# A change to a kernel

A Trainium2 kernel in raw Bass. Each change is traced through the code before it is run; then its result is given, and at the end why.

## The inputs

From the reference program:

~~~python
D_MODEL = 1024
BATCH = 1
SEQ = 1024
DEPTH = 2
DEC_BATCH = 8
DEC_SEQ = 4
PAST_LEN = 4096
PAGE_SIZE = 128
N_EVEN = (DEPTH + 1) // 2
N_ODD = DEPTH // 2
D_A = D_MODEL // 2
CONV_A = 3
D_B = D_MODEL // 2
B_HEADS = 8
B_HEAD_DIM = D_B // B_HEADS
CONV_B = 4
LRU_C = 8.0
D_C = D_MODEL // 2
CONV_C = 31
MLA_HEADS = 8
QK_NOPE = 64
QK_ROPE = 32
V_DIM = D_MODEL // (2 * MLA_HEADS)
Q_RANK = 3 * D_MODEL // 8
KV_RANK = D_MODEL // 4
ROPE_THETA = 10000.0
ATTN_SCALE = (QK_NOPE + QK_ROPE) ** -0.5
Q_BLOCK = 128
N_EXPERTS = 16
N_GROUPS = 4
EXPERTS_PER_GROUP = N_EXPERTS // N_GROUPS
TOP_K = 2
D_EXPERT = D_MODEL // 2
MOE_BLOCK = 128
ALPHA = (2 * DEPTH) ** 0.25
BETA = (8 * DEPTH) ** -0.25
EVEN_IN = 3 * D_A + 2 * D_B
ODD_IN = 2 * D_C + Q_RANK + KV_RANK + QK_ROPE
MIX_OUT_EVEN = D_A + D_B
MIX_OUT_ODD = D_C + MLA_HEADS * V_DIM
kernel_name = 'hybrid_conv_rglru_conformer_mla_moe_step'
~~~

The reference program's inputs, by name, type and shape:

~~~text
x_prompt: float32 [1, 1024, 1024]
x_sample: float32 [8, 4, 1024]
state_conv_a: float32 [1, 8, 2, 512]
state_conv_b: float32 [1, 8, 3, 512]
state_rglru_h: float32 [1, 8, 512]
state_conv_c: float32 [1, 8, 30, 512]
cache_ckv: float32 [320, 1, 128, 256]
cache_kpe: float32 [320, 1, 128, 32]
page_table: int32 [8, 32]
w_in_even: float32 [1, 1024, 2560]
conv_a_w: float32 [1, 3, 512]
conv_b_w: float32 [1, 4, 512]
conv_b_b: float32 [1, 512]
lru_wa: float32 [1, 8, 64, 64]
lru_ba: float32 [1, 512]
lru_wx: float32 [1, 8, 64, 64]
lru_bx: float32 [1, 512]
lru_lambda: float32 [1, 512]
w_out_even: float32 [1, 1024, 1024]
w_in_odd: float32 [1, 1024, 1696]
conv_c_w: float32 [1, 31, 512]
conv_c_b: float32 [1, 512]
ln_c_g: float32 [1, 512]
ln_c_b: float32 [1, 512]
q_norm_g: float32 [1, 384]
w_q_b: float32 [1, 384, 768]
kv_norm_g: float32 [1, 256]
w_uk: float32 [1, 256, 8, 64]
w_uv: float32 [1, 256, 8, 64]
w_out_odd: float32 [1, 1024, 1024]
ln_mix_g: float32 [2, 1024]
ln_mix_b: float32 [2, 1024]
ln_ffn_g: float32 [2, 1024]
ln_ffn_b: float32 [2, 1024]
w_router: float32 [1024, 16]
b_router: float32 [16]
w_exp_in: float32 [2, 16, 1024, 1024]
w_exp_out: float32 [2, 16, 512, 1024]
~~~

## The kernel

This version passes the check below. Parts that the changes do not touch are left out, as marked.

~~~python
import contextlib
import numpy as np
import concourse.bass as bass
from concourse import mybir
from concourse.alu_op_type import AluOpType as ALU
F32 = mybir.dt.float32
I32 = mybir.dt.int32
U32 = mybir.dt.uint32
ACT = mybir.ActivationFunctionType
AX = mybir.AxisListType
P = 128
D = 1024
KD = D // P
PROMPT, SEQS, STEP = 1024, 8, 4
SAMPLE = SEQS * STEP
TOK = PROMPT + SAMPLE
NT = 9
TOKP = NT * P
# ... lines 19 to 21 left out
NC, CW = 3, TOK // 3
TAIL = PROMPT - 2 * CW
ALPHA = 4.0 ** 0.25
EXPERTS, GROUPS, PER_GROUP = 16, 4, 4
# ... lines 26 to 33 left out
QS = HEADS * STEP
# ... lines 35 to 46 left out
class Steps:
    def __init__(self, eng, sem, apart=None):
        self.eng, self.sem, self.base, self.n, self.apart = eng, sem, 0, 0, apart
    def __call__(self, ins):
        ins.then_inc(self.sem, 1)
        self.n += 1
        self.eng.wait_ge(self.sem, self.base + self.n)
        if self.apart is not None:
            self.eng.sem_inc(self.apart, 1)
# ... lines 56 to 62 left out
def build(nc, io):
    ctx = contextlib.ExitStack()
    with ctx:
        sems = {}
        def sem(name):
            if name not in sems:
                sems[name] = ctx.enter_context(nc.semaphore(name))
            return sems[name]
        def keep(name, shape, dt=F32):
            return ctx.enter_context(nc.sbuf_tensor(name, shape, dt))
        def phase(stack):
            return lambda name, shape, dt=F32: stack.enter_context(nc.sbuf_tensor(name, shape, dt))
        PS = ctx.enter_context(nc.psum_tensor("PS", [P, 8, 512], F32))
        xT = keep("xT", [P, KD, TOKP])
        yT = keep("yT", [P, KD, TOKP])
        cst = keep("cst", [P, C_N])
        ident, ones, tri = cst[:, C_ID:C_ID + P], cst[:, C_ONE:C_ONE + P], cst[:, C_TRI:C_TRI + P]
        wr = keep("wr", [P, KD, QS])
        brt = keep("brt", [P, EXPERTS])
# ... lines 82 to 92 left out
        wo = keep("wo", [P, KD, D])
        with contextlib.ExitStack() as st:
            sb = phase(st)
            W5 = sb("W5", [P, 5, KD, P])
            evp = sb("evp", [P, 4, EV_N])
            s8 = sb("s8", [P, 8, 4])
            lruw = sb("lruw", [P, 2, P])
# ... lines 100 to 118 left out
        with contextlib.ExitStack() as st:
# ... lines 120 to 126 left out
            rtmp = sb("rtmp", [P, CW])
# ... lines 128 to 132 left out
            with contextlib.ExitStack() as st2:
                sb = phase(st2)
                W4 = sb("W4", [P, 4, KD, P])
# ... lines 136 to 150 left out
        with contextlib.ExitStack() as st:
            sb = phase(st)
            kv1 = sb("kv1", [P, KD, TOKP])
# ... lines 154 to 172 left out
        with contextlib.ExitStack() as st:
            sb = phase(st)
            yst = sb("yst", [P, 3, KD, P])
# ... lines 176 to 178 left out
            xts = sb("xts", [P, KD, P])
# ... lines 180 to 199 left out
            w1 = [xT[:, :, 0:2 * F_EXP], yT[:, :, 0:2 * F_EXP], wo]
# ... lines 201 to 206 left out
            ex0 = yst[:, 0, :, :].rearrange("p a b -> p (a b)")
            dg = ex0[:, 0:6 * P].rearrange("p (s k c) -> p s k c", s=3, k=2)
            alphas = ex0[:, 6 * P:7 * P]
            sg, hb = ex2[:, 0:P], ex2[:, P:2 * P]
            ht = ex2[:, 2 * P:3 * P].rearrange("p (k t) -> p k t", t=GR)
            ysb = [ex0[:, 0:2 * P], ex0[:, 2 * P:4 * P], ex2[:, 3 * P:5 * P], ex2[:, 5 * P:7 * P]]
        xm = [io["xm0"], io["xm1"]]
        yb = io["yb"]
        block = ctx.enter_context(nc.Block())
        def part(eng):
            eng.sem_inc(sem("apart"), 1)
        def smp(x):
            return x[:, PROMPT:TOK].rearrange("p (b t) -> p b t", t=STEP)
        def mul_add(out, x, scalar, acc):
# ... lines 221 to 247 stand in the diff
                for p in range(5):
                    if p == 3:
                        pe.wait_ge(sem("lru_dve"), 2 * g + 1)
                        pe.wait_ge(sem("in_lruw"), g * 64 + 64)
                        for q in range(6):
                            pe.wait_ge(sem("lru_out"), g * 6 + q + 1)
                            nc.tensor.matmul(PS[:, 5 + q % 3, 0:CW], lruw[:, q % 2, :],
                                             ub[:, q // 2 * CW:(q // 2 + 1) * CW], start=True, stop=True
                                             ).then_inc(sem("lru_mm"), 1)
# ... lines 257 to 277 stand in the diff
                ins = AC(dst, PS[:, (3 * p + c) % 5, 0:CW] if src is None else src, fn)
                ins.then_inc(sem("z_out"), 1)
            with act.Fori(0, 4) as g, A.rounds(g, 4, 4):
                act.wait_ge(sem("states_kept"), 1 + g)
                for c in range(NC):
                    act.wait_ge(sem("z_mm"), 1 + g * 15 + 12 + c + 1)
                    if c < 2:
                        take(g, 0, c, cbp[:, 3 + c * CW:3 + (c + 1) * CW], ACT.Copy)
                A(AC(cbp[:, 3 + 2 * CW:3 + PROMPT], PS[:, 2, 0:TAIL], ACT.Copy))
                take(g, 0, 2, cbs[:, :, 3:7], ACT.Copy, PS[:, 2, TAIL:CW].rearrange("p (b t) -> p b t", t=STEP))
                A(AC(cbs[:, :, 0:3], evp[:, g, EV_SB:EV_H0].rearrange("p (b t) -> p b t", t=3), ACT.Copy))
                act.wait_ge(sem("z_out"), g * 15 + 5 + 3)
                part(act)
                A(AC(ub[:, 0:PROMPT], cbp[:, 0:PROMPT], ACT.Identity, bias=evp[:, g, EV_BB:EV_BB + 1], scale=evp[:, g, EV_CB:EV_CB + 1]))
                part(act)
                AC(smp(ub), cbs[:, :, 0:STEP], ACT.Identity, bias=evp[:, g, EV_BB:EV_BB + 1],
                   scale=evp[:, g, EV_CB:EV_CB + 1]).then_inc(sem("lru_act"), 1)
                for p, dst in ((1, zC), (2, zV)):
                    for c in range(NC):
                        act.wait_ge(sem("z_mm"), 1 + g * 15 + 12 + 3 * p + c + 1)
                        take(g, p, c, dst[:, c * CW:(c + 1) * CW], ACT.Copy)
                for q in range(6):
                    act.wait_ge(sem("lru_mm"), 1 + g * 6 + q + 1)
                    part(act)
                    k = EV_BX if q % 2 else EV_BA
                    AC((ii if q % 2 else rr)[:, q // 2 * CW:(q // 2 + 1) * CW], PS[:, 5 + q % 3, 0:CW], ACT.Sigmoid,
                       bias=evp[:, g, k:k + 1]).then_inc(sem("lru_out"), 1)
                act.wait_ge(sem("lru_out"), g * 6 + 3 + 6)
                part(act)
                AC(th[:, :], rr[:, :], ACT.Tanh, scale=s8[:, 7, bass.ds(g, 1)]).then_inc(sem("lru_act"), 1)
                A(AC(aa[:, :], rr[:, :], ACT.Exp, scale=s8[:, 6, bass.ds(g, 1)]))
                for p, dst, fn in ((3, zB, ACT.Copy), (4, zG, ACT.Gelu_apprx_tanh)):
                    for c in range(NC):
                        act.wait_ge(sem("z_mm"), 1 + g * 15 + 12 + 3 * p + c + 1)
                        take(g, p, c, dst[:, c * CW:(c + 1) * CW], fn)
# ... lines 313 to 326 stand in the diff
            dve.wait_ge(sem("lru_act"), 1)
            D(TS(s8[:, 3, :], s8[:, 1, :], 2.0, None, ALU.add))
            D(nc.vector.reciprocal(s8[:, 3, :], s8[:, 3, :]))
            D(TT(s8[:, 3, :], s8[:, 3, :], s8[:, 1, :], ALU.mult))
            D(TT(s8[:, 4, :], s8[:, 3, :], s8[:, 3, :], ALU.mult))
            D(TS(s8[:, 5, :], s8[:, 4, :], 1.0 / 15, 1.0 / 13, ALU.mult, ALU.add))
            for n in (11, 9, 7, 5, 3, 1):
                D(TT(s8[:, 5, :], s8[:, 5, :], s8[:, 4, :], ALU.mult))
                D(TS(s8[:, 5, :], s8[:, 5, :], 1.0 / n, None, ALU.add))
            D(TT(s8[:, 5, :], s8[:, 5, :], s8[:, 3, :], ALU.mult))
            D(TS(s8[:, 2, :], s8[:, 2, :], 0.0, 8.0, ALU.max, ALU.mult))
            D(mul_add(s8[:, 7, :], s8[:, 5, :], 16.0, s8[:, 2, :]))
            D(TS(s8[:, 6, :], s8[:, 7, :], -1.0, None, ALU.mult))
            PR = slice(0, PROMPT)
            with dve.Fori(0, 4) as g, D.rounds(g, 23, 4):
                def col(k):
                    return evp[:, g, k:k + 1]
# ... lines 344 to 351 left out
                D(nc.vector.tensor_copy(cas[:, :, 0:2], evp[:, g, EV_SA:EV_SB].rearrange("p (b t) -> p b t", t=2)))
# ... lines 353 to 357 left out
                    D(mul_add(ua[:, PR], cap[:, k:k + PROMPT], col(EV_CA + k), ua[:, PR]))
                    D(mul_add(smp(ua), cas[:, :, k:k + STEP], col(EV_CA + k), smp(ua)))
                dve.wait_ge(sem("lru_act"), 3 * g + 3)
                D(TS(t1[:, :], th[:, :], 1.0, None, ALU.add))
                D(nc.vector.reciprocal(t1[:, :], t1[:, :]))
                TT(th[:, :], th[:, :], t1[:, :], ALU.mult).then_inc(sem("lru_dve"), 1)
                D(TT(ii[:, :], ii[:, :], ub[:, :], ALU.mult))
                dve.wait_ge(sem("z_out"), g * 15 + 5 + 12)
                D(TT(yT[:, g, 0:TOK], ua[:, :], zB[:, :], ALU.mult))
                dve.wait_ge(sem("lru_act"), 3 * g + 4)
                D(TT(t1[:, :], sq[:, :], ii[:, :], ALU.mult))
                D(TT(h8[:, :], smp(aa)[:, :, 0], evp[:, g, EV_H0:EV_N], ALU.mult))
                D(TT(smp(t1)[:, :, 0], smp(t1)[:, :, 0], h8[:, :], ALU.add))
                D(nc.vector.memset(smp(aa)[:, :, 0], 0.0))
                D(nc.vector.tensor_tensor_scan(hh[:, :], aa[:, :], t1[:, :], 0.0, ALU.mult, ALU.add))
# ... lines 373 to 379 stand in the diff
            with pool.Fori(0, 4) as g, G.rounds(g, 5, 4):
                pool.wait_ge(sem("yb_done"), g + 1)
                G(CP(evo[:, g, 0:2], cap[:, PROMPT:PROMPT + 2]))
                G(CP(evo[:, g, 2:18].rearrange("p (b t) -> p b t", t=2), cas[:, :, STEP:STEP + 2]))
                G(CP(evo[:, g, 18:21], cbp[:, PROMPT:PROMPT + 3]))
                G(CP(evo[:, g, 21:45].rearrange("p (b t) -> p b t", t=3), cbs[:, :, STEP:STEP + 3]))
                G(CP(evo[:, g, 45:46], hh[:, PROMPT - 1:PROMPT]))
                CP(evo[:, g, 46:54], smp(hh)[:, :, STEP - 1]).then_inc(sem("states_kept"), 1)
            pool.wait_ge(sem("states_kept"), 1 + 4)
            pool.dma_start(io["even_states"], evo[:, :, :]).then_inc(sem("out_states"), 16)
            pool.wait_ge(sem("out_states"), 16)
        def rows(t):
            return bass.ds(ORDER[t] * P, P)
        def load_wo(sp, l):
            wout = io["w_out_even" if l == 0 else "w_out_odd"].rearrange("(k p) n -> p k n", p=P)
            for n in range(2):
                sp.dma_start(wo[:, :, n * 512:(n + 1) * 512], wout[:, :, n * 512:(n + 1) * 512]).then_inc(sem("in_wo"), 16)
        def load_ln(sp, name, l):
            sp.dma_start(lng, io[name + "_g"][l, :].partition_broadcast(P)).then_inc(sem("n_in_w"), 16)
            sp.dma_start(lnb, io[name + "_b"][l, :].partition_broadcast(P)).then_inc(sem("n_in_w"), 16)
        def sp_mix(sp, l):
            x = io["xtok"] if l == 0 else io["x1"]
# ... lines 402 to 404 left out
            for s in range(3):
                sp.dma_start(xres[:, s, :], x[rows(s), :]).then_inc(sem(f"n_in_x{s}"), 16)
# ... lines 407 to 413 left out
            for t in range(NT):
                store(t, t % 3)
                if t + 3 < NT:
                    sp.dma_start(xres[:, t % 3, :], x[rows(t + 3), :]).then_inc(sem(f"n_in_x{t % 3}"), 16)
# ... lines 418 to 423 left out
            sp.sem_inc(sem("m_kept"), 1)
            load_ln(sp, "ln_ffn", l)
        def pe_transpose(src):
            for k in range(KD):
# ... lines 428 to 431 left out
        def mix_piece(t, n, ks, first, last, l):
            for k in ks:
                ins = nc.tensor.matmul(PS[:, mix_bank(t) + n, :], yT[:, (k + 4 * l) % KD, rows(t)], wo[:, k, n * 512:(n + 1) * 512],
                                       start=(first and k == ks[0]), stop=(last and k == ks[-1]))
            return ins
        def pe_mix(pe, l):
# ... lines 438 to 441 left out
            def route_partial(t):
                pe.wait_ge(sem("n_tpo"), 1 + 18 * l + t + 1)
                for k in range(KD):
                    g = k % 4
                    ins = nc.tensor.matmul(PS[g * QS:(g + 1) * QS, 6, 0:P], wr[:, k, :], xts[:, k, :], start=(k < 4), stop=(k >= 4))
                ins.then_inc(sem("m_rp"), 1)
            def route(t):
                pe.wait_ge(sem("m_lp"), 9 * l + t + 1)
                pe.wait_ge(sem("m_lg"), 1 + 9 * l + t)
                nc.tensor.matmul(PS[:, 7, 0:EXPERTS], lgp, cst[:, C_FOLD:C_FOLD + EXPERTS], start=True, stop=True).then_inc(sem("m_rm"), 1)
            def small_parts(t):
# ... lines 453 to 455 left out
                for k in range(KD):
                    for n in range(2):
                        g = k % 4
                        ins = nc.tensor.matmul(PS[g * QS:(g + 1) * QS, mix_bank(t) + n, :], yT[:, (k + 4 * l) % KD, PROMPT:TOK], wo[:, k, n * 512:(n + 1) * 512],
                                               start=(k < 4), stop=(k >= 4))
                ins.then_inc(sem("m_part"), 1)
            def small_fold(t):
                pe.wait_ge(sem("m_held"), l + 1)
                for n in range(2):
                    ins = nc.tensor.matmul(PS[:, mix_bank(t) + n, :], cst[:, C_FOLD:C_FOLD + P], held[:, n * 512:(n + 1) * 512], start=True, stop=True)
                ins.then_inc(sem("m_mm"), 1)
            ks = list(range(KD))
            def multiply(t):
                pe.wait_ge(sem("m_ps"), 9 * l + t + 1)
                mix_piece(t, 0, ks[0:2], True, False, l)
                if t > 1:
                    route(t - 2)
                mix_piece(t, 0, ks[2:], False, True, l)
                mix_piece(t, 1, ks[0:4], True, False, l)
                turn(t - 1)
# ... lines 476 to 481 stand in the diff
                early, late = [0, 1, 2, 4, 5, 6], [3, 7]
                for t in range(2):
                    for n in range(2):
                        mix_piece(t, n, early, True, False, l)
                pe.wait_ge(sem("yb_done"), 4)
                for t in range(2):
                    for n in range(2):
                        ins = mix_piece(t, n, late, False, True, l)
                        if t == 1 and n == 0:
                            turn(0)
                    ins.then_inc(sem("m_mm"), 1)
                route_partial(0)
            else:
                multiply(1)
            for t in range(2, SMALL):
                multiply(t)
# ... lines 498 to 544 left out
                act.wait_ge(sem("m_rp"), 9 * l + t + 1)
                part(act)
                nc.scalar.activation(lgp, PS[:, 6, 0:P], ACT.Copy).then_inc(sem("m_lp"), 1)
                act.wait_ge(sem("m_rm"), 9 * l + t + 1)
                part(act)
                nc.scalar.activation(logits[:, t, :], PS[:, 7, 0:EXPERTS], ACT.Copy).then_inc(sem("m_lg"), 1)
                if t == EARLY - 1:
                    act.wait_ge(sem("m_lg"), 1 + 9 * l + t + 1)
                    nc.scalar.activation(rt[0][:, 0:EARLY, :], logits[:, 0:EARLY, :], ACT.Sigmoid).then_inc(sem("r_sig"), 1)
                    nc.scalar.activation(sroot[:, :], epsc[:, :], ACT.Sqrt)
        def moments(dve, D, x):
            for h in range(2):
                D(nc.vector.bn_stats(stat[:, h, :], x[:, h * 512:(h + 1) * 512]))
            part(dve)
            nc.vector.bn_aggr(mv[:, :], stat[:, :, :].rearrange("p a b -> p (a b)")).then_inc(sem("n_var"), 1)
# ... lines 560 to 571 stand in the diff
                nc.vector.scalar_tensor_tensor(halves(sx[:, :]), halves(xres[:, s, :]), ALPHA, PS[:, bank:bank + 2, :], ALU.mult, ALU.add
                                               ).then_inc(sem("m_ps"), 1)
                dve.wait_ge(sem("m_ps"), 9 * l + t + 2 + 1)
                moments(dve, D, sx)
                dve.wait_ge(sem("n_var"), 18 * l + t + 1)
                dve.wait_ge(sem(f"n_out{s}"), 16 + 96 * l + t // 3 * 16)
                if t >= 3:
                    dve.wait_ge(sem("n_tp"), 18 * l + t - 3 + 1)
                part(dve)
                D(nc.vector.scalar_tensor_tensor(xn[:, s, :], sx[:, :], mv[:, 0:1], lng, ALU.subtract, ALU.mult))
                dve.wait_ge(sem("n_sd"), 18 * l + t + 1)
                D(nc.vector.reciprocal(rstd[:, :], sd[:, :]))
                nc.vector.scalar_tensor_tensor(xn[:, s, :], xn[:, s, :], rstd[:, :], lnb, ALU.mult, ALU.add).then_inc(sem("n_ln"), 1)
        def wide(x, n):
            return x.unsqueeze(len(x.shape)).broadcast_to(list(x.shape) + [n])
        def dve_route(dve, D, l, part_of):
# ... lines 588 to 591 left out
            i4 = cst[:, C_IOTA4:C_IOTA4 + 4]
            def select(t0, t1):
                n_t, ts = t1 - t0, slice(t0, t1)
                n_q = n_t * GROUPS
                D(TT(sel[:, ts, :], sc[:, ts, :], brt[:, :].unsqueeze(1).broadcast_to([P, n_t, EXPERTS]), ALU.add))
# ... lines 597 to 620 left out
                return TT(by_expert(tmp)[:, ts, :], A[:, ts, :], wide(cst[:, C_VALID + t0:C_VALID + t1], EXPERTS), ALU.mult)
            if part_of == 0:
                D(TT(later[:, :, :], i4.unsqueeze(2).broadcast_to([P, 4, 4]), i4.unsqueeze(1).broadcast_to([P, 4, 4]), ALU.is_gt))
                D(TS(by_expert(pos), cst[:, C_LANE:C_LANE + NT].unsqueeze(2).broadcast_to([P, NT, EXPERTS]), 1.0, None, ALU.min))
# ... lines 625 to 639 left out
            D(nc.vector.tensor_tensor_scan(ends[:, :], cst[:, C_ONE:C_ONE + EXPERTS], room[:, :], 0.0, ALU.mult, ALU.add))
            D(TT(starts[:, :], ends[:, :], room[:, :], ALU.subtract))
            D(TT(pos[:, :, :], PS[:, 0, 0:NT * EXPERTS].rearrange("p (e t) -> p t e", t=NT), starts[:, :].unsqueeze(1).broadcast_to([P, NT, EXPERTS]), ALU.add))
            for k, oh in enumerate((oh1, oh2)):
# ... lines 644 to 649 left out
            D(TT(ohl, cst[:, C_LANE:C_LANE + GR].unsqueeze(1).broadcast_to([P, 2 * NT, GR]), wide(lof[:, :], GR), ALU.is_equal))
            D(TT(ohl, ohl, wide(cst[:, C_TOK:C_TOK + 2 * NT], GR), ALU.mult))
            for q in range(0, 2 * NT, 6):
                TT(ohh[:, q:q + 6, :], cst[:, C_ROW:C_ROW + NB].unsqueeze(1).broadcast_to([P, 6, NB]), wide(hif[:, q:q + 6], NB),
# ... lines 654 to 666 left out
            TS(table[:, :], PS[:, 3, 0:NB], float(QU), cst[:, C_QUART:C_QUART + 1], ALU.mult, ALU.add).then_inc(sem("r_plan"), 1)
            for k, oh in enumerate((oh1, oh2)):
# ... lines 669 to 679 left out
        def pe_route(pe, l):
# ... lines 681 to 693 left out
            nc.tensor.matmul(PS[:, 3, 0:NB], cst[:, C_FOLD:C_FOLD + P], lanes, start=True, stop=True).then_inc(sem("r_table"), 1)
        def first_of(eng, e):
            return eng.value_load(plan[0:1, e + EXPERTS:e + EXPERTS + 1] if isinstance(e, int) else plan[0:1, bass.ds(e + EXPERTS, 1)], min_val=0, max_val=MAX_GR - 2)
        def pairs_of(eng):
            return eng.value_load(plan[0:1, 3 * EXPERTS:3 * EXPERTS + 1], min_val=TOK // GR, max_val=MAX_GR // 2)
        def rounds_of(eng):
            at = 3 * EXPERTS + 1
            return eng.value_load(plan[0:1, at:at + 1], min_val=1, max_val=(MAX_GR // 2 - 2) // 2), eng.value_load(plan[0:1, at + 1:at + 2], min_val=1, max_val=2)
        def total_of(eng):
            return eng.value_load(plan[0:1, 3 * EXPERTS - 1:3 * EXPERTS], min_val=2 * TOK // GR, max_val=MAX_GR)
        def load_w1(sp, e, s):
            w1d = io["w_exp_in"].rearrange("(e k p) n -> p e k n", p=P, k=KD)
            for h in range(2):
                sp.dma_start(w1[s][:, h * 4:h * 4 + 4, :], w1d[:, e, h * 4:h * 4 + 4, :]).then_inc(sem(f"e_in_w1_{s}"), 16)
        def load_w2(sp, e, s):
            w2d = io["w_exp_out"].rearrange("(e k p) n -> p e k n", p=P, k=F_EXP // P)
            sp.dma_start(w2[s], w2d[:, e, :, :]).then_inc(sem(f"e_in_w2_{s}"), 16)
        def sp_experts(sp, l):
# ... lines 712 to 722 left out
            for s in range(3):
                sp.dma_start(xres[:, s, :], xm[l][rows(s), :]).then_inc(sem(f"n_in_x{s}"), 16)
        def pool_experts(pool, l):
# ... lines 726 to 730 left out
            with pool.Fori(0, pairs) as i:
# ... lines 732 to 740 left out
        def pe_experts(pe, l):
            u = f"e{l}_"
            pe.wait_ge(sem("r_plan"), l + 1)
            def up(s, g):
# ... lines 745 to 747 left out
                for k in range(KD):
                    for q in range(QU):
                        ins = nc.tensor.matmul(PS[q * GR:(q + 1) * GR, 0, 0:2 * P], xtb[:, k, :], w1[s][:, k, q * 2 * P:(q + 1) * 2 * P],
                                               start=(k == 0), stop=(k == KD - 1))
# ... lines 752 to 762 left out
            for e in range(EXPERTS):
# ... lines 764 to 774 left out
                with pe.Fori(0, n - 1) as j:
# ... lines 776 to 780 left out
        def act_experts(act, l):
# ... lines 782 to 797 left out
            with act.Fori(0, quads) as j:
                for b in range(2):
                    pair(j * 2 + b, b)
            with act.Fori(0, rest) as r:
# ... lines 802 to 805 left out
        def dve_experts(dve, l):
            u = f"e{l}_"
            dve.sem_inc(sem(u + "h"), 1)
            dve.sem_inc(sem(u + "ht"), 1)
# ... lines 810 to 838 left out
            with dve.Fori(0, quads) as j:
                for b in range(2):
                    pair(j * 2 + b, b, j)
            with dve.Fori(0, rest) as r:
# ... lines 843 to 851 left out
        rms = sqb[0:3 * QS, 0, 0:2 * CW].rearrange("p (n w) -> p n w", n=2)
        def load_w4(sp, m):
            n, col, width = BLOCKS[m]
            w_in = io["w_in_odd"].rearrange("(k p) n -> p k n", p=P)
            src = w_in[:, :, col:col + width] if col is not None else io["w_kpe"].rearrange("(k p) n -> p k n", p=P)
            sp.dma_start(W4[:, m % 4, :, 0:width], src).then_inc(sem(f"in_w_{m % 4}"), 16)
        def sp_ffn(sp, l):
            out = io["x1"] if l == 0 else io["y"]
            for t in range(NT):
                if t + 3 < NT:
                    sp.wait_ge(sem("f_sum"), 9 * l + t + 1)
                    sp.dma_start(xres[:, t % 3, :], xm[l][rows(t + 3), :]).then_inc(sem(f"n_in_x{t % 3}"), 16)
# ... lines 864 to 868 left out
                sp.wait_ge(sem(f"n_out{s}"), 16 + 96 * l + 96)
        def pool_ffn(pool, l):
            pairs = pairs_of(pool)
            quads, rest = rounds_of(pool)
            for n in range(2):
                pool.wait_ge(sem(f"e{l}_yb{n}"), (quads + rest) * 16 + 16)
                pool.wait_ge(sem(f"e{l}_yb{2 + n}"), quads * 16 + 32)
            part(pool)
            for t in range(NT):
                if t >= 3:
                    pool.wait_ge(sem("f_sum"), 9 * l + t - 3 + 1)
                for k, dst in enumerate((y1, y2)):
                    pool.indirect_dma_start(out=dst[:, t % 3, :], out_offset=None, in_=yb,
                                            in_offset=bass.IndirectOffsetOnAxis(ap=dest[:, t, k:k + 1].bitcast(U32), axis=0)
                                            ).then_inc(sem(f"f_g{t % 3}"), 16)
# ... lines 884 to 890 stand in the diff
                part(pe)
                for n in range(2):
                    nc.tensor.matmul(PS[:, 2 - t % 2 * 2 + n, :], alphas, xres[:, s, n * 512:(n + 1) * 512], start=True, stop=False)
                pe.wait_ge(sem(f"f_g{s}"), 96 * l + t // 3 * 32 + 32)
                for n in range(2):
                    for k, y in enumerate((y1, y2)):
                        ins = nc.tensor.matmul(PS[:, 2 - t % 2 * 2 + n, :], dg[:, s, k, :], y[:, s, n * 512:(n + 1) * 512], start=False, stop=(k == 1))
                ins.then_inc(sem("f_sum"), 1)
            def turn(t):
                if l == 0:
                    pe.wait_ge(sem("n_ln"), 9 + t + 1)
                    pe.wait_ge(sem("n_tpo"), 1 + 9 + t)
                    pe_transpose(xn[:, t % 3, :])
            for t in range(NT):
                add_up(t)
# ... lines 906 to 908 left out
        def act_ffn(act, A, l):
# ... lines 910 to 915 left out
            def channel_major(t):
                if l == 0:
                    act.wait_ge(sem("n_tp"), 9 + t + 1)
                    part(act)
                    AC(xT[:, :, rows(t)], PS[:, 4:6, :].rearrange("p a (b c) -> p (a b) c", c=P), ACT.Copy).then_inc(sem("n_tpo"), 1)
# ... lines 921 to 955 left out
        def sp_odd(sp):
            for dst, src in ((odp[:], io["od_pack"]), (gqk[:, 0:5], io["gqk"]), (cosq[:], io["cosq"]), (sinq[:], io["sinq"]),
                             (wuv[:], io["wuv"].rearrange("(k p) n -> p k n", p=P)), (pages[:], io["page_table"])):
                sp.dma_start(dst, src).then_inc(sem("in_odd"), 16)
            for name, dst in (("wqp", wqp), ("wqs", wqs)):
                sp.dma_start(dst[:], io[name].rearrange("(k p) n -> p k n", p=P)).then_inc(sem("in_attn_w"), 16)
# ... lines 962 to 964 left out
        def pe_odd(pe):
            pe.sem_inc(sem("o_mm"), 9)
            pe.wait_ge(sem("n_tpo"), 1 + 2 * NT)
            def chunks(slot, n0, m=P):
                for c in range(NC):
                    pe.wait_ge(sem("o_out"), n0 + c + 1)
                    for k in range(KD):
                        ins = nc.tensor.matmul(PS[0:m, (n0 + c) % 6, 0:CW], W4[:, slot, k, 0:m], xT[:, k, c * CW:(c + 1) * CW],
                                               start=(k == 0), stop=(k == KD - 1))
                    ins.then_inc(sem("o_mm"), 1)
            def squares(bank, qs, ready):
                pe.wait_ge(sem("o_sq"), ready)
                for q in qs:
                    for c in range(NC):
                        ins = nc.tensor.matmul(PS[c * QS:(c + 1) * QS, bank, 0:CW], ones[:, 0:QS], SQ_OF(q)[:, c * CW:(c + 1) * CW],
                                               start=(q == qs[0]), stop=(q == qs[-1]))
                ins.then_inc(sem("o_sum"), 1)
            def spread(n, kind):
# ... lines 983 to 987 left out
                for c in range(NC):
                    nc.tensor.matmul(PS[:, 3 * (n % 2) + c, 0:CW], ones[c * QS:(c + 1) * QS, :], rms[c * QS:(c + 1) * QS, kind, :],
                                     start=True, stop=True).then_inc(sem("o_mm"), 1)
            for m, (n, col, width) in enumerate(BLOCKS):
# ... lines 992 to 998 left out
            def rotary_part(n):
                a, c = divmod(n, NC)
                if n >= 2:
                    pe.wait_ge(sem("a_pe"), n - 1)
                for w, half in ((wqp, 0), (wqs, 1)):
                    for k in range(3):
                        ins = nc.tensor.matmul(PS[:, 6 - 6 * (n % 2) + half, 0:CW], w[:, k, a * P:(a + 1) * P], qT[:, k, c * CW:(c + 1) * CW],
# ... lines 1006 to 1012 left out
        def act_odd(act, A):
            AC = nc.scalar.activation
            act.sem_inc(sem("o_out"), 6)
            act.wait_ge(sem("o_zero"), 1)
            def glu(g):
                act.wait_ge(sem("o_prods"), 1 + g)
                for p, dst, fn in ((0, zs, ACT.Sigmoid), (1, za, ACT.Copy)):
                    n = GLU_AT[g][p]
                    for c in range(NC):
                        act.wait_ge(sem("o_mm"), 10 + 3 * n + c + 1)
                        AC(dst[:, c * CW:(c + 1) * CW], PS[:, 3 * (n % 2) + c, 0:CW], fn).then_inc(sem("o_out"), 1)
            for g in range(3):
                glu(g)
            for q in range(6):
                n = 6 + q
                for c in range(NC):
                    cc = slice(c * CW, (c + 1) * CW)
                    act.wait_ge(sem("o_mm"), 10 + 3 * n + c + 1)
                    m, dst = (P, qT[:, q, cc]) if q < 3 else (P, ckvT[:, q - 3, cc]) if q < 5 else (2 * ROPE, kraw[:, cc])
                    AC(dst, PS[0:m, 3 * (n % 2) + c, 0:CW], ACT.Copy).then_inc(sem("o_out"), 1)
# ... lines 1033 to 1035 left out
            for n, size in enumerate((Q_RANK, KV_RANK)):
                act.wait_ge(sem("o_sum"), n + 1)
                AC(rms[:, n, :], PS[0:3 * QS, 6 + n, 0:CW], ACT.Sqrt, scale=1024.0 / size, bias=eps6[0:3 * QS, :]).then_inc(sem("o_root"), 1)
# ... lines 1039 to 1042 left out
        def pool_odd(pool, G):
# ... lines 1044 to 1058 left out
            pool.dma_start(io["odd_states"][:, :, 0:30], osp[:, :, :]).then_inc(sem("out_odd"), 16)
            pool.dma_start(io["odd_states"][:, :, 30:270], odp[:, :, OD_S:OD_N]).then_inc(sem("out_odd"), 16)
            pool.wait_ge(sem("o_scaled"), 3)
            pool.dma_start(io["out_ckvT"].rearrange("(k p) t -> p k t", p=P), ckvT[:, :, 0:TOK]).then_inc(sem("out_odd"), 16)
            pool.dma_start(io["out_kpeT"], kpeT[:, :]).then_inc(sem("out_odd"), 16)
            pool.wait_ge(sem("out_odd"), 64)
        def dve_odd(dve, D):
# ... lines 1066 to 1068 left out
            D(TS(pgi[:, :], pages[:, :], float(SUBS), cst[:, C_SUB:C_SUB + 1], ALU.mult, ALU.add))
# ... lines 1070 to 1074 left out
            dve.sem_inc(sem("o_zero"), 1)
            PR = slice(0, PROMPT)
# ... lines 1077 to 1093 left out
            def rotary_part(n):
                a, c = divmod(n, NC)
                cc = slice(c * CW, (c + 1) * CW)
                bank = 6 - 6 * (n % 2)
                dve.wait_ge(sem("a_pemm"), n + 1)
                D(TT(peT[:, a, cc], PS[:, bank, 0:CW], cosq[:, cc], ALU.mult))
                D(TT(rtmp[:, :], PS[:, bank + 1, 0:CW], sinq[:, cc], ALU.mult))
                TT(peT[:, a, cc], peT[:, a, cc], rtmp[:, :], ALU.add).then_inc(sem("a_pe"), 1)
            def scale(x, g):
                parts = x.rearrange("p (c w) -> p c w", c=NC)
                return nc.vector.scalar_tensor_tensor(parts, parts, gqk[:, g:g + 1], PS[:, 3:6, 0:CW], ALU.mult, ALU.mult)
# ... lines 1105 to 1110 left out
            dve.sem_inc(sem("o_scaled"), 1)
# ... lines 1112 to 1114 left out
            dve.sem_inc(sem("o_scaled"), 1)
# ... lines 1116 to 1119 left out
            dve.sem_inc(sem("o_scaled"), 1)
# ... lines 1121 to 1125 left out
        def sp_prompt(sp):
            sp.wait_ge(sem("o_mm"), 10 + 48)
            sp.wait_ge(sem("a_pe"), 1)
            wq, wk = io["wqn"].rearrange("(k p) n -> p k n", p=P), io["wuk"].rearrange("(k p) n -> p k n", p=P)
            with sp.Fori(0, 2) as a:
# ... lines 1131 to 1135 left out
        def pe_prompt(pe):
# ... lines 1137 to 1139 left out
            pe.sem_inc(sem("a_yt"), 2)
# ... lines 1141 to 1164 left out
            with pe.Fori(0, 2) as a:
                for pp in range(2):
# ... lines 1167 to 1173 left out
                    for c in range(NC):
                        for k in range(3):
                            ins = nc.tensor.matmul(PS[:, c, 0:CW], wqn[:, pp, k, :], qT[:, k, c * CW:(c + 1) * CW], start=(k == 0), stop=(k == 2))
# ... lines 1177 to 1201 left out
        def act_prompt(act, A):
# ... lines 1203 to 1222 left out
            with act.Fori(0, 2) as a:
                for pp in range(2):
# ... lines 1225 to 1229 left out
                    AC(Q[0][0:NOPE, :].rearrange("p (c w) -> p c w", c=NC), PS[0:NOPE, 0:NC, 0:CW], ACT.Copy).then_inc(sem("a_q"), 1)
                    act.wait_ge(sem("a_q"), a * 2 + pp + 1)
                    act.wait_ge(sem("a_k"), a * 4 + pp * 2 + 2)
                    act.sem_inc(sem("a_qk"), 1)
# ... lines 1234 to 1242 left out
        def dve_prompt(dve, D):
            dve.wait_ge(sem("a_pe"), 6)
            dve.wait_ge(sem("out_odd"), 64)
            def maximum(u, u0):
# ... lines 1247 to 1250 left out
                D(TT(PS[:, bank, col:col + P], PS[:, bank, col:col + P], cst[:, C_CAUSAL:C_CAUSAL + P], ALU.add))
# ... lines 1252 to 1258 left out
            with dve.Fori(0, 2) as a, D.rounds(a, 2 * (5 + 16 * 3 + UNIT_TAPS), 2):
                for pp in range(2):
# ... lines 1261 to 1266 left out
                    D(nc.vector.tensor_copy(Q[1][0:NOPE, :].rearrange("p (c w) -> p c w", c=NC), PS[NOPE:P, 0:NC, 0:CW]))
                    dve.sem_inc(sem("a_qk"), 1)
# ... lines 1269 to 1286 left out
            dve.sem_inc(sem("o_conv"), 1)
            TT(csq[:, 3, :], uc[:, 3, :], uc[:, 3, :], ALU.mult).then_inc(sem("o_sq"), 1)
        kv = [xT, kv1]
# ... lines 1290 to 1300 left out
        def sp_sample(sp):
            sp.wait_ge(sem("a_yt"), 2 + 32)
            sp.wait_ge(sem("a_qns"), 8)
            for n in range(2):
                sp.dma_start(wukT[n], io["wukT"][:, 4 * n:4 * n + 4, :]).then_inc(sem("in_attn_w"), 16)
            sp.wait_ge(sem("o_sum"), 3)
            load_wo(sp, 1)
        def sequences(eng, body):
            body(0, 0, True, False)
            with eng.Fori(0, 3) as i:
# ... lines 1311 to 1314 left out
        def pool_sample(pool):
            CP = nc.gpsimd.tensor_copy
            def gather(b, h):
                pool.indirect_dma_start(out=half_of(b % 2, h), out_offset=None, in_=io["cache"],
# ... lines 1319 to 1342 left out
        def pe_sample(pe):
            pe.wait_ge(sem("o_conv"), 1 + 4)
            pe.wait_ge(sem("o_sq"), 5 + 4)
            for bank, x in enumerate((uc, csq)):
                for g in range(4):
                    for c in range(NC):
                        ins = nc.tensor.matmul(PS[c * QS:(c + 1) * QS, bank, 0:CW], ones[:, 0:QS], x[:, g, c * CW:(c + 1) * CW], start=(g == 0), stop=(g == 3))
# ... lines 1350 to 1359 left out
            for n in range(2):
                for c in range(NC):
                    ins = nc.tensor.matmul(PS[:, 3 * n + c, 0:CW], ones[c * QS:(c + 1) * QS, :], mrs[c * QS:(c + 1) * QS, 0, n * CW:(n + 1) * CW],
# ... lines 1363 to 1366 left out
            fold = cst[:, C_FOLD:C_FOLD + P]
            def body(b, s, first, last):
# ... lines 1369 to 1401 left out
                            ins = nc.tensor.matmul(PS[g * QS:(g + 1) * QS, 4, j * P:(j + 1) * P], qpb[:, s, j, :], KT[:, g, :],
                                                   start=False, stop=(j == 3))
                    ins.then_inc(sem("d_s"), 1)
                def weigh(sv, h, k):
                    pe.wait_ge(sem("d_ctd"), b * 10 + (1 if last else k + 1))
                    for j in range(4):
                        for g in range(4):
                            ins = nc.tensor.matmul(out_bank(sv, h)[g * QS:(g + 1) * QS, :], PTd[:, h, j, g * QS:(g + 1) * QS],
                                                   slot(sv, h, 4 * g + j)[:, :], start=(j == 0), stop=(j == 3 and not (h and g == 0)))
                    if h:
                        ins = nc.tensor.matmul(out_bank(sv, h)[0:QS, :], PTn[:, :], ckn[:, :], start=False, stop=True)
                    ins.then_inc(sem("d_pv"), 1)
                if not last:
                    turn(0, 0, 0)
                    turn(0, 1, 1)
                    turn_rotary(0, 2)
                ks = [4, 5, 6, 7, 0, 1, 2, 3]
                if last:
                    pe.wait_ge(sem("in_wo"), 64)
                    pe.wait_ge(sem("a_yt"), 2 + 32)
                    pe.wait_ge(sem("m_ps"), 9 + 1)
                    pe.wait_ge(sem("d_cta"), 80)
                    pe.wait_ge(sem("d_ctd"), 80)
                    mix_piece(0, 0, ks[0:3], True, False, 1)
                if not first:
                    pe.wait_ge(sem("d_mx"), b)
                    nc.tensor.transpose(PS[0:1, 5, 0:P], mxr[:, :], ident)
                    turn_weights(1, 2, b * 2 - 1)
                if last:
                    pe.wait_ge(sem("o_yc"), 4)
                    mix_piece(0, 0, ks[3:6], False, False, 1)
                if not last:
                    turn(0, 2, 3)
                    turn(0, 3, 4)
                if not first:
                    pe.wait_ge(sem("d_mr"), b)
                    nc.tensor.matmul(PS[:, 5, A_BC:A_BC + 1], m4[:, :, :].rearrange("p a b -> p (a b)"), ones[0:1, 0:1],
# ... lines 1439 to 1471 left out
            pe.sem_inc(sem("d_oc"), 1)
# ... lines 1473 to 1482 left out
        def act_sample(act, A):
            AC = nc.scalar.activation
            act.wait_ge(sem("o_sum"), 3)
            mean, dev = (mrs[0:3 * QS, 0, n * CW:(n + 1) * CW] for n in range(2))
            AC(mean, PS[0:3 * QS, 0, 0:CW], ACT.Copy, scale=1.0 / (512 * QS)).then_inc(sem("o_var"), 1)
# ... lines 1488 to 1495 left out
            for n in range(2):
                AC(mrs[:, n, :].rearrange("p (c w) -> p c w", c=NC), PS[:, 3 * n:3 * n + 3, 0:CW], ACT.Copy).then_inc(sem("o_root"), 1)
# ... lines 1498 to 1539 left out
        def dve_sample(dve, D):
# ... lines 1541 to 1547 left out
            dve.sem_inc(sem("d_qp"), 1)
            dve.wait_ge(sem("o_var"), 1)
            mean, dev = (mrs[0:3 * QS, 0, n * CW:(n + 1) * CW] for n in range(2))
            D(nc.vector.scalar_tensor_tensor(dev, mean, -1024.0, mean, ALU.mult, ALU.mult))
            mul_add(dev, PS[0:3 * QS, 1, 0:CW], 1.0 / 512, dev).then_inc(sem("o_var"), 1)
# ... lines 1553 to 1562 left out
            new = cst[0:QS, C_NEW:C_NEW + SEQS * SAMPLE].rearrange("p (b k) -> p b k", k=SAMPLE)
            TR = nc.vector.tensor_reduce
            def body(b, s, first, last):
# ... lines 1566 to 1601 left out
                else:
                    dve.wait_ge(sem("d_ctd"), 2)
                    dve.sem_inc(sem("d_ctd"), 1)
# ... lines 1605 to 1639 left out
                    take(9)
                    if ends:
                        normalise(7)
                if not first:
                    dve.wait_ge(sem("d_pv"), b * 2)
                    D(TS(olr[:, :], out_bank(1 - s, 0), wr2[:, 0:1], None, ALU.mult))
                    mul_add(olr[:, :], out_bank(1 - s, 1), wr2[:, 1:2], olr[:, :]).then_inc(sem("d_ol"), 1)
            with D.rounds(0, 1, 1):
                body(0, 0, True, False)
            with dve.Fori(0, 3) as i, D.rounds(i, 2 * 12, 3):
                body(i * 2 + 1, 1, False, False)
                body(i * 2 + 2, 0, False, False)
            body(7, 1, False, False)
            body(8, 0, False, True)
        @block.sync
# ... lines 1655 to 1664 stand in the diff
            sp.wait_ge(sem("out_states"), 16)
            sp_mix(sp, 0)
            sp_experts(sp, 0)
            sp_ffn(sp, 0)
            sp.wait_ge(sem("n_tp"), 2 * NT)
            sp_odd(sp)
            sp_prompt(sp)
            sp_sample(sp)
            sp.wait_ge(sem("d_yt"), 2)
            sp_mix(sp, 1)
            sp_experts(sp, 1)
            sp_ffn(sp, 1)
        @block.gpsimd
        def _(pool):
            G = Steps(pool, sem("pool_step"), sem("apart"))
            for name in ("states_kept", "o_prods"):
                pool.sem_inc(sem(name), 1)
            pool_even(pool, G)
            pool_experts(pool, 0)
            pool_ffn(pool, 0)
            pool_odd(pool, G)
            pool_sample(pool)
            pool_experts(pool, 1)
            pool_ffn(pool, 1)
        @block.tensor
# ... lines 1690 to 1696 stand in the diff
            pe_experts(pe, 0)
            pe_ffn(pe, 0)
            pe_odd(pe)
            pe_prompt(pe)
            pe_sample(pe)
            pe_mix(pe, 1)
            pe_route(pe, 1)
            pe_experts(pe, 1)
# ... lines 1705 to 1710 stand in the diff
            for l in range(2):
                for n in range(4):
                    act.sem_inc(sem(f"e{l}_yb{n}"), 16)
            act_even(act, A)
            act_mix(act, 0)
            act_route(act, A, 0)
            act_experts(act, 0)
            act_ffn(act, A, 0)
            act_odd(act, A)
            act_prompt(act, A)
            act_sample(act, A)
            act_mix(act, 1)
            act_route(act, A, 1)
            act_experts(act, 1)
            act_ffn(act, A, 1)
        @block.vector
        def _(dve):
            D = Steps(dve, sem("dve_step"))
            for name in ("e0_y_out", "e1_y_out", "o_conv"):
                dve.sem_inc(sem(name), 1)
            for l in range(2):
                dve.sem_inc(sem(f"e{l}_xtb"), 2)
# ... lines 1733 to 1771 left out
def kernel(**inp):
# ... lines 1773 to 1784 left out
    arrays = {
        "cst": constants(), "xT0": np.ascontiguousarray(x.T), "xtok": xpad,
        "w_in_even": inp["w_in_even"][0], "w_out_even": inp["w_out_even"][0],
        "lru_wa": inp["lru_wa"][0].reshape(512, 64), "lru_wx": inp["lru_wx"][0].reshape(512, 64),
        "ev_pack": np.concatenate([by_channel(a) for a in (
# ... lines 1790 to 1802 left out
        "w_router": np.concatenate([inp["w_router"], np.zeros((D, QS - EXPERTS), inp["w_router"].dtype)], axis=1), "b_router": inp["b_router"],
        "ln_mix_g": inp["ln_mix_g"], "ln_mix_b": inp["ln_mix_b"], "ln_ffn_g": inp["ln_ffn_g"], "ln_ffn_b": inp["ln_ffn_b"],
        "w_exp_in": inp["w_exp_in"].reshape(-1, QU, KD, GR, 2, QU, P).transpose(0, 2, 1, 3, 5, 4, 6).reshape(-1, 2 * F_EXP),
# ... lines 1806 to 1808 left out
    io = {}
    arrays = {name: np.ascontiguousarray(a) for name, a in arrays.items()}
    for name, a in arrays.items():
        io[name] = nc.dram_tensor("in_" + name, list(a.shape), mybir.dt.from_np(a.dtype), kind="ExternalInput").ap()
    arrays = {"in_" + name: a for name, a in arrays.items()}
    for name, shape in (("y", [TOKP, D]), ("even_states", [P, 4, 54]), ("odd_states", [P, 4, 270]),
                        ("out_ckvT", [KV_RANK, TOK]), ("out_kpeT", [ROPE, TOK])):
        io[name] = nc.dram_tensor(name, shape, F32, kind="ExternalOutput").ap()
    for name, shape, dt in (("xm0", [TOKP, D], F32), ("xm1", [TOKP, D], F32), ("x1", [TOKP, D], F32),
                            ("yb", [NB * GR, D], F32)):
        io[name] = nc.dram_tensor(name, shape, dt, kind="Internal").ap()
    build(nc, io)
# ... lines 1821 to 1834 left out
~~~

## The check

Each version is built for the chip and then run in the instruction-level simulator with its race detector on. The run must end, and the outputs must be finite and agree with the reference within bounds. A version can fail by a data race, a semaphore race, a deadlock, NaN or inf, wrong values, a read of memory that it has not written, or a refusal by the build. The simulator fills memory that was never written with NaN and refuses most reads of bytes that still belong to an earlier tile. The race detector takes semaphore waits and drains, with what follows from them, as order. Queue order serves between TensorE's matmuls and transposes, except in the row-tile case below; on another engine it does not order a compute instruction's write after an earlier compute instruction's read, whatever the distance. It also counts as data races, when nothing orders them, two engines on one PSUM bank and 32-partition quadrant, reads included; two matmuls from different row tiles of one tiling mode into one bank and quadrant; and two Pool instructions in which different Q7 cores both read or both write the same 16 partitions, the cores being counted from each operand's start partition. A wait on an engine's compute instruction covers its earlier compute instructions. Most reads of SBUF or PSUM bytes last written under another tensor's name are refused, padding included.

## Change 1, to the kernel above

~~~diff
--- before.py
+++ after.py
@@ -221,27 +221,35 @@
             return nc.vector.scalar_tensor_tensor(out, x, scalar, acc, ALU.mult, ALU.add)
         TT = nc.vector.tensor_tensor
         TS = nc.vector.tensor_scalar
-        def load_input(eng, c):
+        HALVES = [slice(0, KD // 2), slice(KD // 2, KD)]
+        def load_input(eng):
             x = io["xT0"].rearrange("(k p) t -> p k t", p=P)
-            eng.dma_start(xT[:, :, c * CW:(c + 1) * CW], x[:, :, c * CW:(c + 1) * CW]).then_inc(sem("in_x"), 16)
+            for h, name in enumerate(("in_x", "n_in_x0")):
+                eng.dma_start(xT[:, HALVES[h], 0:CW], x[:, HALVES[h], 0:CW]).then_inc(sem(name), 16)
+            for c in range(1, NC):
+                eng.dma_start(xT[:, :, c * CW:(c + 1) * CW], x[:, :, c * CW:(c + 1) * CW]).then_inc(sem(f"n_in_x{c}"), 16)
         def sp_even(sp):
             w_in = io["w_in_even"].rearrange("(k p) n -> p k n", p=P)
-            load_input(sp, 0)
-            sp.wait_ge(sem("even_prep"), 1)
-            with sp.Fori(0, 4) as g:
+            def weights(g):
                 for p, j in enumerate((4, 1, 2, 0, 3)):
                     sp.wait_ge(sem("z_mm"), 1 + g * 15 + 3 * p)
                     if p == 1:
-                        sp.wait_ge(sem("in_x"), 16)
-                        sp.wait_ge(sem("in_w_0"), g * 16 + 16)
+                        sp.wait_ge(sem(f"n_in_x{NC - 1}"), 16)
                     part(sp)
                     sp.dma_start(W5[:, p, :, :], w_in[:, :, bass.ds(g * P + j * 512, P)]).then_inc(sem(f"in_w_{p}"), 16)
                     if p == 0:
+                        sp.wait_ge(sem("even_prep"), 1)
                         sp.wait_ge(sem("lru_mm"), 1 + g * 6)
                         for n, w in enumerate(("lru_wa", "lru_wx")):
                             for h in range(2):
                                 sp.dma_start(lruw[64 * h:64 * h + 64, n, 64 * h:64 * h + 64],
                                              io[w][bass.ds((g * 2 + h) * 64, 64), :]).then_inc(sem("in_lruw"), 16)
+            weights(0)
+            sp.dma_start(cst[:], io["cst"]).then_inc(sem("in_const"), 16)
+            sp.dma_start(wr[:], io["w_router"].rearrange("(k p) n -> p k n", p=P)).then_inc(sem("in_const"), 16)
+            sp.dma_start(brt[:], io["b_router"].partition_broadcast(P)).then_inc(sem("in_const"), 16)
+            with sp.Fori(0, 3) as i:
+                weights(i + 1)
         def pe_even(pe):
             pe.sem_inc(sem("z_mm"), 12)
             with pe.Fori(0, 4) as g:
@@ -257,21 +265,20 @@
                     pe.wait_ge(sem(f"in_w_{p}"), g * 16 + 16)
                     for c in range(NC):
                         n = 3 * p + c
-                        if p == 0:
-                            pe.wait_ge(sem("in_x"), c * 16 + 16)
+                        if p == 0 and c > 0:
+                            pe.wait_ge(sem(f"n_in_x{c}"), 16)
                         pe.wait_ge(sem("z_out"), g * 15 + n + 1)
                         for k in range(KD):
+                            if p == 0 and c == 0 and k % (KD // 2) == 0:
+                                pe.wait_ge(sem("n_in_x0" if k else "in_x"), 16)
                             ins = nc.tensor.matmul(PS[:, n % 5, 0:CW], W5[:, p, k, :], xT[:, k, c * CW:(c + 1) * CW],
                                                    start=(k == 0), stop=(k == KD - 1))
                         ins.then_inc(sem("z_mm"), 1)
         def act_even(act, A):
             AC = nc.scalar.activation
-            for c in range(1, NC):
-                act.wait_ge(sem("in_x"), c * 16)
-                load_input(act, c)
             act.sem_inc(sem("z_out"), 5)
             act.sem_inc(sem("lru_out"), 3)
-            act.wait_ge(sem("in_const"), 64)
+            act.wait_ge(sem("in_const"), 16)
             act.wait_ge(sem("even_prep"), 2)
             AC(s8[:, 1, :], s8[:, 0, :], ACT.Exp, scale=-1.0).then_inc(sem("lru_act"), 1)
             def take(g, p, c, dst, fn, src=None):
@@ -313,14 +320,13 @@
                 act.wait_ge(sem("lru_dve"), 2 * g + 2)
                 AC(sq[:, :], th[:, :], ACT.Sqrt, scale=2.0).then_inc(sem("lru_act"), 1)
         def dve_even(dve, D):
-            D(nc.vector.memset(lruw[:, :, :], 0.0))
+            nc.vector.memset(lruw[:, :, :], 0.0).then_inc(sem("even_prep"), 1)
             D(nc.vector.memset(lng, 0.0))
-            dve.sem_inc(sem("even_prep"), 1)
             D(nc.vector.memset(cbp[:, 0:3], 0.0))
             D(nc.vector.memset(cap[:, 0:2], 0.0))
             D(nc.vector.memset(yT[:, :, TOK:TOKP], 0.0))
             D(nc.vector.memset(epsc[:, :], 1e-5))
-            dve.wait_ge(sem("in_const"), 64)
+            dve.wait_ge(sem("in_const"), 16)
             lam = evp[:, :, EV_LAM]
             D(TS(s8[:, 2, :], lam, -1.0, None, ALU.mult))
             TT(s8[:, 0, :], s8[:, 2, :], lam, ALU.max).then_inc(sem("even_prep"), 1)
@@ -373,7 +379,8 @@
                 TT(yT[:, g + 4, 0:TOK], zG[:, :], hh[:, :], ALU.mult).then_inc(sem("yb_done"), 1)
         def pool_even(pool, G):
             CP = nc.gpsimd.tensor_copy
-            pool.wait_ge(sem("even_prep"), 1)
+            pool.wait_ge(sem("in_w_4"), 16)
+            pool.wait_ge(sem("even_prep"), 2)
             for r in range(2 * TOK, NB * GR, P):
                 n = min(P, NB * GR - r)
                 pool.dma_start(yb[r:r + n, :], lng[0:n, :]).then_inc(sem("yb_rest"), 16)
@@ -476,6 +483,7 @@
                 mix_piece(t, 1, ks[4:], False, True, l).then_inc(sem("m_mm"), 1)
                 route_partial(t - 1)
             if l == 0:
+                pe.wait_ge(sem("in_const"), 64)
                 pe.wait_ge(sem("in_wo"), 32)
                 pe.wait_ge(sem("z_out"), 5 + 60)
                 pe.wait_ge(sem("yb_done"), 3)
@@ -560,12 +568,13 @@
         def dve_mix(dve, D, l):
             if l == 0:
                 dve.sem_inc(sem("m_ps"), 2)
+            dve.wait_ge(sem("in_const"), 64)
             dve.wait_ge(sem("n_in_w"), 64 * l + 32)
             for t in range(NT):
                 s, bank = t % 3, mix_bank(t)
                 if t == NT - 1:
                     dve_route(dve, D, l, 0)
-                dve.wait_ge(sem(f"n_in_x{s}"), 96 * l + t // 3 * 16 + 16)
+                dve.wait_ge(sem(f"n_in_x{s}"), 16 + 96 * l + t // 3 * 16 + 16)
                 dve.wait_ge(sem("m_mm"), 9 * l + t + 1)
                 part(dve)
                 halves = lambda x: x.rearrange("p (a b) -> p a b", a=2)
@@ -884,7 +893,7 @@
         def pe_ffn(pe, l):
             def add_up(t):
                 s = t % 3
-                pe.wait_ge(sem(f"n_in_x{s}"), 96 * l + 48 + t // 3 * 16 + 16)
+                pe.wait_ge(sem(f"n_in_x{s}"), 16 + 96 * l + 48 + t // 3 * 16 + 16)
                 pe.wait_ge(sem("f_diag"), 9 * l + t + 1)
                 if t >= 2:
                     pe.wait_ge(sem("f_free"), 9 * l + t - 2 + 1)
@@ -1655,10 +1664,6 @@
         def _(sp):
             for s in range(3):
                 sp.sem_inc(sem(f"n_out{s}"), 16)
-            sp.dma_start(cst[:], io["cst"]).then_inc(sem("in_const"), 16)
-            sp.dma_start(evp[:], io["ev_pack"]).then_inc(sem("in_const"), 16)
-            sp.dma_start(wr[:], io["w_router"].rearrange("(k p) n -> p k n", p=P)).then_inc(sem("in_const"), 16)
-            sp.dma_start(brt[:], io["b_router"].partition_broadcast(P)).then_inc(sem("in_const"), 16)
             sp_even(sp)
             load_wo(sp, 0)
             sp.wait_ge(sem("yb_done"), 4)
@@ -1690,7 +1695,6 @@
         def _(pe):
             for name in ("z_mm", "lru_mm", "e0_up", "e1_up", "e0_down", "e1_down", "o_mm", "a_proj"):
                 pe.sem_inc(sem(name), 1)
-            pe.wait_ge(sem("in_const"), 64)
             pe_even(pe)
             pe_mix(pe, 0)
             pe_route(pe, 0)
@@ -1705,6 +1709,8 @@
             pe_ffn(pe, 1)
         @block.scalar
         def _(act):
+            load_input(act)
+            act.dma_start(evp[:], io["ev_pack"]).then_inc(sem("in_const"), 16)
             A = Steps(act, sem("act_step"))
             for name in ("n_tpo", "m_lg", "a_pt"):
                 act.sem_inc(sem(name), 1)
~~~

### Trace

1. The hunks in order.
 - `load_input` now loads xT chunk 0 as two k-halves on `in_x` and `n_in_x0`, chunk 1 on `n_in_x1` and chunk 2 on `n_in_x2`.
 - `sp_even` becomes `weights(g)`. It runs once for g=0, then `cst`, `wr` and `brt` are loaded on `in_const`, then a Fori runs over g=1..3. The `even_prep` wait moves inside p=0.
 - `pe_even` waits on `in_x` and the `n_in_x` names instead of counting on `in_x`.
 - `act_even` loses its loads, and its `in_const` threshold drops from 64 to 16.
 - `dve_even`: the lruw memset itself increments `even_prep`, and `in_const` is waited to 16.
 - `pool_even` waits for `in_w_4` 16 and `even_prep` 2.
 - `pe_mix` (l=0) and `dve_mix` wait for `in_const` 64, and the `n_in_x{s}` thresholds gain 16 in `dve_mix` and `pe_ffn`.
 - The sync block loses its four constant loads, and PE loses its initial `in_const` wait.
 - The scalar block opens with `load_input(act)`, then loads `evp` with `in_const` += 16.

2. xT coverage. CW = 1056/3 = 352 and KD = 8, so the halves are k 0..3 and 4..7 of columns 0..351, and chunks 1 and 2 cover 352..703 and 704..1055. PE at p=0, c=0 waits `in_x` at k=0 and `n_in_x0` at k=4; c=1 and c=2 wait `n_in_x1` and `n_in_x2`. Each semaphore has one 16 at that time. Every matmul read therefore has its producer waited for. The c=0 accumulation group is only split by a wait, with start at k=0 and stop at k=7. This closes.

3. Could a later increment of `n_in_x0` meet PE's wait for 16? The next increments are the xres loads in `sp_mix`, issued after `sp.wait_ge(sem("yb_done"), 4)`. The fourth `yb_done` is for g=3 and depends on zG, hence on z_mm of that round, hence on PE having passed its p=0 waits. SP's own wait on `n_in_x2` is earlier in SP's program. This closes.

4. Shifted thresholds. Per layer and per s, `sp_mix` issues t=s, s+3, s+6, which is 48; `sp_experts` plus `sp_ffn` give another 48. That is 96 per layer after the initial 16. At l=0, t=0 `dve_mix` waits for 32; at l=0, t=8 for 16+32+16 = 64. `pe_ffn` l=0, t=0 waits for 16+48+16 = 80, and l=1, t=8 for 16+96+48+32+16 = 208, the final total 16+192. These agree. Any such wait in the omitted lines cannot be judged.

5. Startup of SP. `z_mm` starts at 1+12 = 13. `weights(0)` waits for 1, 4, 7, 10 and 13, all met by those initial increments. At p=0 it waits for `even_prep` 1, which the lruw memset gives with no predecessor, and `lru_mm` 1, which is initial. At p=1 it waits for `n_in_x2` 16, which the scalar engine's DMA gives. There is no cycle. For g=1, p=0 the wait is z_mm 16, after PE's first three chunks of g=0 (13+3). PE's g=0 p=3 lruw wait of 64 is four DMAs of 16. Rounds 1 to 3 keep the old counts.

6. `even_prep`. The first increment is the lruw memset and the second is `TT(s8[:, 0, :]...)`, after several D steps on the same engine. A wait for 1 covers lruw. The pool wait for 2 covers the lng memset, waited for by its D step. Removing one D step changes the straight-line count; `Steps` counts with `self.n`, so D's own target follows. This closes.

7. `in_w_4` 16 on Pool: could round 1's load fill it? That load waits for `z_mm` 28, which needs PE's g=0 p=4 neighbourhood and so PE's own passage of `in_w_4` 16. The first sixteen are all in before any later one starts. This closes.

8. Who reads `cst`, `wr` and `brt` before 64? The printed even phase reads evp, s8, lruw and W5 but no cst. PE in `pe_mix` waits for 64 before its products and the routing; `dve_mix` waits for 64 at its head. The total is 16 (evp) + 48 = 64. Some act and pool lines are left out, so only the printed ones are closed.

9. Does `in_const` >= 16 mean that evp has landed? Scalar: `act.dma_start(evp[:], ...).then_inc(sem("in_const"), 16)`. Vector: `dve.wait_ge(sem("in_const"), 16)`, then `D(TS(s8[:, 2, :], lam, -1.0, ...))`, where lam is in evp. SP: after `weights(0)`, `sp.dma_start(cst[:], ...).then_inc(sem("in_const"), 16)`, then wr and brt on the same semaphore.

 For 16 to identify evp, SP must not start cst before evp has landed, or before the waiters have passed. By step 5, `weights(0)` waits only for initial z_mm and lru_mm counts, the first `even_prep`, and `n_in_x2` 16. The last is for the DMA issued just before evp on the scalar queue, and says nothing of evp's completion. The Trainium skill's page on DMA (why a DMA increments its semaphore by 16) says that each participating engine adds its own +1 and that two DMAs in flight on one semaphore can fill each other's count. It also says that completion is not FIFO per issuing engine.

10. A concrete schedule: evp's queue has given 10 of its 16; cst, issued by SP, gives 6 on other engines. `in_const` is 16 and Vector reads lam while part of evp is not written. Could `even_prep` 2 protect this? It is raised by the TT after that wait, and SP waits only for 1, so it orders nothing for cst. In the old code the waits were for 64, the sum of all four loads, so no mixture could pass. Now two waits (`act` and `dve`) for 16 stand against four DMAs from two engines, with no order between evp's increments and the other three. That is a wait which different increments can meet.

11. Does timing excuse it? evp is small and is issued early, while cst sits behind five W5 loads and four lruw loads, so real values would likely be right. Issue time is not order, however, and between the `evp` load and the other three loads or the reads of `evp` the detector takes only waits and drains, with what follows from them. The same absence makes the evp read unordered in the bad mixture, but the ambiguity lies in the semaphore itself.

12. Weighing. Placement, counts, deadlock and the xT reads close. The open fault is `in_const` at 16, shared by evp on the scalar queue and cst, wr and brt on the sync queue. It is present on every schedule as missing order and is met at the start of the even phase. The forecast is that the race detector reports a semaphore race on `in_const`; a data race on evp is the less likely form of report.

Verdict before the run: it fails with a semaphore race (chance of passing: 14 in 100).

### Result

The version failed with a semaphore race.

~~~text
SemaphoreRace: SP (I-77) increments semaphore 114:in_const from 16 to 32 and is not ordered after Activation (I-9441)'s wait for it >= 16, which can be met by Activation (I-9426) (incremented it to 16) and also by this update: on hardware the wait may pass after either.
~~~

## Trying a fix

Steps 9 and 10 found this: Activation (I-9426) is the `evp` load that lifts `in_const` to 16, I-9441 the scalar wait, and SP (I-77) a constant load taking it to 32. One SP wait for 16 before `cst` orders all three loads and also covers Vector's wait.

~~~diff
--- before.py
+++ after.py
@@ -246,4 +246,5 @@
                                              io[w][bass.ds((g * 2 + h) * 64, 64), :]).then_inc(sem("in_lruw"), 16)
             weights(0)
+            sp.wait_ge(sem("in_const"), 16)
             sp.dma_start(cst[:], io["cst"]).then_inc(sem("in_const"), 16)
             sp.dma_start(wr[:], io["w_router"].rearrange("(k p) n -> p k n", p=P)).then_inc(sem("in_const"), 16)
~~~

Before `cst` is issued only `evp` can raise `in_const`, so SP's wait proves all sixteen increments landed; the later three loads follow the increments both early waits counted. The total stays 64. No cycle arises, because the scalar block issues `evp` without waiting. The remaining risk is a left-out reader of `cst` or waiter on a shifted `n_in_x` count, which the first report may have hidden; it weighs less than the closed fault. Chance of passing: 86 in 100.

The patched version passed the check.

The run confirms the patched version under the check; it was not run on a chip. The patch cures the fault: all sixteen `evp` increments precede the `cst` load, for both early waits. It gives up the overlap of the `evp` load with the `cst`, `wr` and `brt` loads, but keeps every line of the change. Moving the `evp` load to another semaphore of the kernel whose later increments are ordered after both early waits would also mend it, with both early waits moved, the waits for 64 lowered to 48 and that semaphore's other waits raised by 16.

## Why change 1 failed

For a wait for at least a count, a later increment is safe when it is ordered after the wait, or after the increments that the wait counted. SP's `cst` load was ordered after neither. Before the change the waits for 64 took the sum of all four loads, so no mixture could pass. The fault could show on a chip: the Trainium skill's DMA page says two DMAs in flight on one semaphore can fill each other's count, so `evp` could be read before it lands.

The trace in hindsight. The forecast of the trace was right. Step 9 decided it, by showing that SP's waits before `cst` say nothing of `evp`, and step 10 added the mixed count of 10 and 6. The result settles that doubt for Activation's wait; Vector's wait, also raised in step 10, is not named by the message. The counts recomputed agree: 13 initial `z_mm`, thresholds 32, 64, 80 and 208, and the 64 of `in_const`. The pass of the patched version supports steps 3, 4 and 7, whose lines it keeps. Step 8 rests partly on left-out lines and says so; the pass leaves no fault there that the check reports.

To carry over. When a wait for the sum of several DMAs is lowered to the count of one, check that every other DMA on that semaphore is ordered after that wait or after the increments it counts, or give the early load a semaphore whose later increments are.
